# A change to a kernel

A Trainium2 kernel in raw Bass. Each change is traced through the code before it is run; then its result is given, and at the end why.

## The inputs

From the reference program:

~~~python
D_MODEL = 1024
BATCH = 1
SEQ = 1024
DEPTH = 1
CHUNK = 64
D_MIX = D_MODEL
A_WIDTH = 512
A_GROUPS = 4
A_GROUP_DIM = A_WIDTH // A_GROUPS
A_BLOCK = 128
B_HEADS = 8
B_HEAD_DIM = 64
B_WIDTH = B_HEADS * B_HEAD_DIM
B_KV_DIM = B_HEAD_DIM
IDX_HEADS = 8
IDX_DIM = 64
TOPK_MAX = 256
Q_BLOCK = 128
NORM_EPS = 1e-6
NEG = -1e30
IN_SIZES = (A_WIDTH, A_WIDTH, A_WIDTH,
            B_WIDTH, B_KV_DIM, B_KV_DIM, B_WIDTH,
            IDX_HEADS * IDX_DIM, IDX_DIM, IDX_HEADS)
D_IN = 3272
kernel_name = "hybrid_sgu_dsa_chunk_causal_block"
_drawn_inputs = setup_inputs
def setup_inputs(seed: int = 0) -> dict:
    key = jax.random.key(seed)
    ks = jax.random.split(key, 11)
    f32 = jnp.float32
    return {
        "x": jax.random.normal(ks[0], (BATCH, SEQ, D_MODEL), f32),
        "norm_gain": 1.0 + 0.02 * jax.random.normal(ks[1], (DEPTH, D_MODEL), f32),
        "w_in": jax.random.normal(ks[2], (DEPTH, D_MODEL, D_IN), f32) * D_MODEL ** -0.5,
        "sgu_norm_gain": 1.0 + 0.02 * jax.random.normal(ks[3], (DEPTH, A_WIDTH), f32),
        "sgu_w": jax.random.normal(ks[4], (DEPTH, A_GROUPS, A_BLOCK, A_BLOCK), f32) * A_BLOCK ** -0.5,
        "sgu_b": 1.0 + 0.1 * jax.random.normal(ks[5], (DEPTH, A_GROUPS, A_BLOCK), f32),
        "q_norm_gain": 1.0 + 0.02 * jax.random.normal(ks[6], (DEPTH, B_HEAD_DIM), f32),
        "k_norm_gain": 1.0 + 0.02 * jax.random.normal(ks[7], (DEPTH, B_HEAD_DIM), f32),
        "idx_k_norm_gain": 1.0 + 0.02 * jax.random.normal(ks[8], (DEPTH, IDX_DIM), f32),
        "branch_norm_gain": 1.0 + 0.02 * jax.random.normal(ks[9], (DEPTH, D_MIX), f32),
        "w_out": jax.random.normal(ks[10], (DEPTH, D_MIX, D_MODEL), f32) * D_MIX ** -0.5,
    }
def setup_inputs(seed=0):
    import zlib
    import numpy as np
    out = dict(_drawn_inputs(seed))
    spreads = {}
    factors = {'sgu_norm_gain': 8.0,
     'sgu_b': 2.994,
     'q_norm_gain': 8.0,
     'k_norm_gain': 8.0,
     'branch_norm_gain': 5.554}
    for name, (base, spread) in spreads.items():
        noise = np.random.default_rng([zlib.crc32(name.encode()), seed]).standard_normal(out[name].shape)
        drawn = base * np.exp(spread * noise) if base else spread * noise
        out[name] = __import__('jax').numpy.asarray(drawn.astype(out[name].dtype))
    for name, factor in factors.items():
        out[name] = (out[name] * factor).astype(out[name].dtype)
    return out
~~~

## The kernel

This version passes the check below. Parts that the changes do not touch are left out, as marked.

~~~python
from contextlib import ExitStack
import concourse.bass as bass
from concourse import mybir
F32 = mybir.dt.float32
F32R = mybir.dt.float32r
F16 = mybir.dt.float16
BF16 = mybir.dt.bfloat16
I32 = mybir.dt.int32
I8 = mybir.dt.int8
ALU = mybir.AluOpType
ACT = mybir.ActivationFunctionType
AX = mybir.AxisListType
P = 128
HALF = 64
BANK = 512
TOPK = 256
# ... lines 17 to 19 left out
def hybrid_block(nc, x, norm_gain, w_in, sgu_norm_gain, sgu_w, sgu_b, q_norm_gain, k_norm_gain,
                 idx_k_norm_gain, branch_norm_gain, w_out, out):
    _, S, D = x.shape
    T = S // P
    KB = D // P
    G = sgu_w.shape[1]
    H = 8
    DH = q_norm_gain.shape[1]
    A_W = G * P
    B_W = H * DH
    T0 = TOPK // P
# ... lines 31 to 40 left out
    KVI, IQ, BQ, AV, AU, AZ, BZ, O1, O2 = range(9)
    chunk_src = {IQ: o_iq, AV: o_av, AU: o_au, AZ: o_az, BZ: o_bz, BQ: o_bq}
    def unit(c, t):
        return t if c == KVI else T * c + t - T0
    UNITS = unit(BZ, T - 1) + 1
    def keys(t):
# ... lines 47 to 53 stand in the diff
    ctx = ExitStack()
    with ctx:
        def psum(name, shape):
            return ctx.enter_context(nc.psum_tensor(name, shape, F32))
# ... lines 58 to 62 left out
        def place(name, shape, dt, at=None):
# ... lines 64 to 66 left out
            where = top[0] if at is None else at
            if at is None:
# ... lines 69 to 71 left out
        w_hi = [place(f"w_hi{i}", [P, KB, BANK], F32R) for i in range(2)]
        w_lo = [place(f"w_lo{i}", [P, KB, BANK], F32R) for i in range(2)]
        NSTAGE = 3
        stage = place("stage", [P, NSTAGE, BANK], F32)
        mixT_hi = place("mixT_hi", [P, KB, P], F32R, at=top[0] - 4 * NSTAGE * BANK)
        ysq = place("ysq", [P, B_W], F32, at=top[0] - 4 * BANK)
# ... lines 78 to 100 left out
        res = [column(lo_f32, 7)] * (T - 1)
# ... lines 102 to 176 left out
        def out_bank(t, n):
            if t == T - 2 and n == 1:
                return ps_lg[1][:, 0:BANK]
            return ps_out[:, :] if t < T - 1 else ps_lg[0][:, BANK * n:BANK * (n + 1)]
# ... lines 181 to 273 left out
        m_lo_done = sem("m_lo_done")
        out_acc = sem("out_acc")
        out_ready = sem("out_ready")
        out_stored = sem("out_stored")
# ... lines 278 to 285 left out
        Q_AT, MIX_AT, YT_AT = 2, 6, (5, 1)
        for t in range(T):
            if t == 0:
                tp_plan.append(("q", 0))
            for h in range(H):
                if h == YT_AT[0]:
                    tp_plan.append(("y", t, 0))
                if h == YT_AT[1] and t > 0:
# ... lines 294 to 296 left out
                if h == Q_AT and t + 1 < T:
# ... lines 298 to 300 left out
        tp_slot = {key: n % 2 for n, key in enumerate(tp_plan)}
        STEPS_BZ = [3] * 8 + [2] * 4
        assert sum(STEPS_BZ) == KB * (T - FREE)
        last_units = {}
        for m in range(len(STEPS_BZ)):
# ... lines 306 to 312 stand in the diff
        def head_no(t, h):
            return H * t + h
        groups_before = {t: H * t + H * max(0, t - 4) for t in range(T + 1)}
# ... lines 316 to 320 left out
        def tp_release(key):
# ... lines 322 to 332 left out
            if kind == "m":
                return m_lo_done, 2 * key[1] + key[2] + 1
# ... lines 335 to 337 left out
        def w_block(n):
            c, k = divmod(n, KB)
            gain = (g_in if c < O1 else g_out)[:, k:k + 1]
            if c == KVI:
                return kvi_raw[:, k, :], gain, w_hi[0][:, k, 0:N0], w_lo[0][:, k, 0:N0]
            if c == O2:
# ... lines 344 to 348 left out
        def _(sp):
            def load_x(t):
                if t >= 4:
                    sp.wait_ge(xT_done, t - 3)
                    sp.wait_ge(ss_done, t - 3)
                sp.dma_start(x_in[:, t % 4, :], x[0, P * t:P * (t + 1), :]).then_inc(x_loaded[t % 4], 16)
            def load_w(c, k):
                c, k = c + k // KB, k % KB
                n = KB * (c - 1) + k
                if n >= NSTAGE:
                    sp.wait_ge(w_lo_done, KB + n - NSTAGE + 1)
# ... lines 360 to 363 left out
                sp.dma_start(stage[:, n % NSTAGE, :], src).then_inc(stage_loaded[n % NSTAGE], 16)
            def rows(t):
                return slice(P * t, P * (t + 1))
            def load_q(t):
                if t >= 2:
                    sp.wait_ge(qT_done, t - 1)
                sp.dma_start(q_in[t % 2][:, :], q_dram[rows(t), :]).then_inc(q_loaded[t % 2], 16)
            load_x(0)
            w_rows = w_in[0].rearrange("(k p) n -> p k n", p=P)
            for i in range(2):
                if i == 1:
                    load_x(1)
                half = slice(KB // 2 * i, KB // 2 * (i + 1))
                sp.dma_start(kvi_raw[:, half, 0:NKV], w_rows[:, half, o_bk:o_bk + NKV]).then_inc(kvi_loaded[i], 16)
                sp.dma_start(kvi_raw[:, half, NKV:N0], w_rows[:, half, o_ik:o_ik + NIK]).then_inc(kvi_loaded[i], 16)
# ... lines 379 to 382 left out
            with nc.allow_non_contiguous_dma(reason="gains as columns, a few KiB"):
                sp.dma_start(g_out[:, :], col(branch_norm_gain[0], P)).then_inc(consts_loaded, 16)
                sp.dma_start(bias_s[:, :], sgu_b[0].rearrange("g i -> i g")).then_inc(consts_loaded, 16)
            sp.dma_start(vg_row[:, :], sgu_norm_gain[0].partition_broadcast(P)).then_inc(consts_loaded, 16)
            sp.dma_start(sgu_raw[:, :, :], sgu_w[0].rearrange("g i j -> i g j")).then_inc(sgu_loaded, 16)
# ... lines 388 to 395 left out
            def store_z(t):
                sp.wait_ge(proj_evac, unit(BZ, t) + 1)
                sp.dma_start(z_dram[P * t:P * (t + 1), :],
                             nat[:, unit(BZ, t) % 2, :]).then_inc(z_stored[t % 2], 16)
            def store_q(t):
                sp.wait_ge(q_normed, t + 1)
# ... lines 402 to 410 left out
            for c in (AU, AZ, BZ):
                for k in range(NSTAGE - 1 if c == AU else 0, KB):
                    load_w(c, k)
                if c == AZ:
                    for i in range(2):
                        sp.wait_ge(q_stored[i], 16 * T // 2)
                    sp.wait_ge(vgain_done, T)
                    for t in range(2):
                        load_q(t)
            def load_z(t):
                if t >= 2:
                    sp.wait_ge(mixB_done, t - 1)
                sp.dma_start(z_in[t % 2], z_dram[rows(t), :].rearrange("p (k c) -> p k c", c=P)
                             ).then_inc(z_loaded[t % 2], 16)
            for t in range(T):
                if t == 0:
                    for k in range(NSTAGE):
                        load_w(O1, k)
                elif t + NSTAGE - 1 < KB:
                    load_w(O1, t + NSTAGE - 1)
# ... lines 431 to 436 left out
                if t == 6:
                    for k in range(KB):
                        sp.dma_start(last_raw[k], w_out[0, P * k:P * (k + 1), BANK:2 * BANK].rearrange(
# ... lines 440 to 442 left out
            def load_res(t):
                if t == T - 1:
                    sp.wait_ge(max_done, H * 5)
                elif t >= 1:
                    sp.wait_ge(out_stored, 16 * t)
                sp.dma_start(res[t], x[0, rows(t), :].rearrange("p (k c) -> p k c", c=P)
                             ).then_inc(*res_signal(t))
            def store_out(t):
                sp.wait_ge(out_ready, 2 * (t + 1))
                sp.dma_start(out[0, rows(t), :].rearrange("p (k c) -> p k c", c=P),
                             res[t]).then_inc(out_stored, 16)
            sp.wait_ge(proj_done, UNITS)
            load_res(0)
            for i in range(2):
                sp.wait_ge(z_stored[i], 16 * T // 2)
            for t in range(T + 2):
# ... lines 459 to 462 left out
                if 2 <= t < T + 1:
                    store_out(t - 2)
                if 1 <= t - 1 < T - 1:
                    load_res(t - 1)
                if t == T - 1:
                    load_res(T - 1)
            for n in range(2):
                sp.wait_ge(out_ready, 2 * T - 1 + n)
                sp.dma_start(out[0, rows(T - 1), BANK * n:BANK * (n + 1)].rearrange("p (k c) -> p k c", c=P),
                             res[T - 1][:, 4 * n:4 * n + 4, :]).then_inc(out_stored, 16)
            sp.wait_ge(out_stored, 16 * (T + 1))
        @block.gpsimd
        def _(pool):
            pool.memset(ident[:, :], 0.0).then_inc(setup_step, 1)
            pool.wait_ge(setup_step, 1)
            pool.affine_select(out=ident[:, :], in_=ident[:, :], compare_op=ALU.not_equal, fill=1.0, base=0,
                               pattern=[[-1, P]], channel_multiplier=1).then_inc(ident_ready, 1)
# ... lines 480 to 485 left out
            def rstd_rows(t):
                pool.wait_ge(ss_done, t + 1)
                pool.tensor_scalar(rstd_x[:, t:t + 1], ss_x[:, t:t + 1], 1.0 / D, EPS, ALU.mult,
                                   ALU.add).then_inc(ms_ready, 1)
# ... lines 490 to 492 left out
            def k_rows(t):
                rows = kvi[:, t % 2, :]
                pool.wait_ge(proj_evac, unit(KVI, t) + 1)
                pool.tensor_copy(v_hl[:, t, 0:DH], rows[:, DH:NKV]).then_inc(kvi_used, 1)
                pool.tensor_scalar(idx_w[:, t, :], rows[:, NKV + DH:N0], IDX_SCALE, 1.0,
                                   ALU.mult, ALU.mult).then_inc(kvi_used, 1)
                pool.wait_ge(kvi_used, 3 * t + 1)
                pool.tensor_tensor(v_hl[:, t, DH:2 * DH], rows[:, DH:NKV], v_hl[:, t, 0:DH].bitcast(F32),
                                   ALU.subtract).then_inc(kvi_used, 1)
                pool.wait_ge(kstat_done, 2 * (t + 1))
                pool.tensor_scalar(krstd[:, t % 2, :], kstat[:, t % 2, 1:3], EPS, 1.0,
                                   ALU.add, ALU.mult).then_inc(kms_ready, 1)
# ... lines 505 to 516 left out
            def av(t):
                pool.wait_ge(vstat_done, t + 1)
                pool.tensor_scalar(vrstd[:, :], vstat[:, :, 1], EPS, 1.0, ALU.add, ALU.mult).then_inc(veps_done, 1)
# ... lines 520 to 522 left out
                rows = nat[:, unit(AV, t) % 2, :]
                for g in range(G):
                    cols = rows[:, P * g:P * (g + 1)]
                    last = pool.tensor_scalar(cols, cols, vstat[:, g, 0:1], vrstd[:, g:g + 1], ALU.subtract,
                                              ALU.mult)
                last.then_inc(vhat_done, 1)
                pool.wait_ge(vhat_done, t + 1)
                pool.tensor_tensor(rows, rows, vg_row[:, :], ALU.mult).then_inc(vgain_done, 1)
# ... lines 531 to 535 left out
            def au_r(t):
                pool.wait_ge(ya_ms_done, t + 1)
                pool.tensor_scalar(ya_r[:, t, :], ya_ms[:, t, :], EPS, 1.0, ALU.add, ALU.mult).then_inc(ya_eps_done, 1)
# ... lines 539 to 541 left out
                for g in range(G):
                    cols = y_a[:, t, P * g:P * (g + 1)]
                    last = pool.tensor_scalar(cols, cols, ya_r[:, t, g:g + 1], 1.0, ALU.mult, ALU.mult)
                last.then_inc(ya_normed, 1)
# ... lines 546 to 550 left out
            def bq(t):
# ... lines 552 to 554 left out
                pool.tensor_scalar(qr[:, :], qss[:, :], 1.0 / DH, EPS, ALU.mult, ALU.add).then_inc(q_step, 1)
# ... lines 556 to 571 left out
            pool.tensor_tensor(succ[:, SPLIT:T], cand[:, SPLIT:T], delta[:, SPLIT:T],
                               ALU.add).then_inc(succ_ready, 1)
            def finish_b(t):
# ... lines 575 to 587 left out
                pool.tensor_tensor(yr[:, :], yss[:, :], den_eps[:, :], ALU.add).then_inc(y_step, 1)
# ... lines 589 to 599 left out
            def last_w(k):
                raw, gain, hi, lo = w_block(KB * O2 + k)
                pool.wait_ge(w_hi_done, KB * O2 + k + 1)
# ... lines 603 to 611 left out
        def _(act):
# ... lines 613 to 618 left out
            def hi_w(n):
                c, k = divmod(n, KB)
                if c == KVI:
                    if n == 0:
                        act.wait_ge(g_in_loaded, 16)
                    if k % (KB // 2) == 0:
                        act.wait_ge(kvi_loaded[k // (KB // 2)], 32)
                elif c == O2:
                    act.wait_ge(last_w_loaded[k // 4], 64)
                else:
                    m = n - KB
                    act.wait_ge(stage_loaded[m % NSTAGE], 16 * (m // NSTAGE + 1))
                if n == KB * O1:
                    act.wait_ge(consts_loaded, CONSTS)
                if k == 0 and c >= 2:
                    act.wait_ge(proj_done, T if c == 2 else unit(c - 1, 0))
                raw, gain, hi, _ = w_block(n)
                act.activation(hi, raw, ACT.Copy, scale=gain).then_inc(w_hi_done, 1)
# ... lines 637 to 655 left out
            def hi_k(t):
                act.wait_ge(kT_done, t + 1)
                if t == 0:
                    act.wait_ge(consts_loaded, CONSTS)
                slot = ps_tp[tp_slot[("k", t)]]
                act.activation(k_hh[:, P * t:P * (t + 1)], slot[:, 0:P], ACT.Copy,
                               scale=gk[:, 0:1]).then_inc(k_hi_done, 1)
                act.activation(ki_hh[:, P * t:P * (t + 1)], slot[:, P:2 * P], ACT.Copy,
                               scale=gik[:, 0:1]).then_inc(k_hi_done, 1)
            hi_x(0)
            for k in range(KB):
                hi_w(k)
            hi_x(1)
            square_x(0)
            square_x(1)
            for t in range(T):
                evac_kvi(t)
# ... lines 673 to 684 stand in the diff
                AU: lambda t: (ya_done, t + 1),
                AZ: lambda t: (mixA_done, t + 1),
                BZ: lambda t: (z_stored[t % 2], 16 * (t // 2 + 1)),
                BQ: lambda t: (q_stored[t % 2], 16 * (t // 2 + 1)),
            }
            order = [(IQ, t) for t in range(T0, T)] + [(c, t) for c in (BQ, AV, AU, AZ, BZ) for t in range(T)]
            func = {IQ: ACT.Copy, AV: ACT.Gelu_apprx_tanh, AU: ACT.Gelu_apprx_tanh, AZ: ACT.Silu,
                    BZ: ACT.Silu, BQ: ACT.Copy}
            def evac(c, t):
                u = unit(c, t)
                act.wait_ge(proj_done, u + 1)
                i = order.index((c, t))
# ... lines 697 to 708 left out
            def tanh_z(t):
                u = unit(BZ, t)
                act.wait_ge(proj_done, u + 1)
                act.wait_ge(half_rstd_ready, 1)
                act.wait_ge(z_stored[t % 2], 16 * (t // 2))
                act.activation(nat[:, u % 2, :], ps_proj[u % 2][:, :], ACT.Tanh,
                               scale=half_rstd[:, t:t + 1]).then_inc(z_tanh, 1)
# ... lines 716 to 749 left out
            def w_and(c, t):
                hi_w(KB * (c + 1) + t)
# ... lines 752 to 760 left out
            def hi_q(t):
# ... lines 762 to 764 left out
                for odd in range(2):
                    half = slice(HALF * odd, HALF * (odd + 1))
                    act.activation(q_stack[t % 2][0:HALF, odd:H:2, :],
                                   ps_tp[tp_slot[("q", t)]][half, :].rearrange("p (h s) -> p h s", h=H // 2),
                                   ACT.Copy, scale=gq[half, 0:1]).then_inc(q_hi_done, 1)
# ... lines 770 to 789 left out
            def exps(t, h):
# ... lines 791 to 794 left out
                rows = probs[m % 2][:, 0:t + 1, :]
# ... lines 796 to 798 left out
            def hi_pT(t, h):
                m = head_no(t, h)
                for g in range(1 + (t >= 4)):
                    blocks = slice(4 * g, min(t + 1, 4 * g + 4))
# ... lines 803 to 808 left out
                    if g == 0 and m == 4 * H + 2:
                        act.wait_ge(w_lo_done, KB * (O2 + 1))
                    act.copy(probsT(xT_hi, m)[:, blocks, 0:P],
                             ps_tp[tp_slot[("p", t, h, g)]][:, 0:P * nb].rearrange("p (b s) -> p b s", b=nb)
                             ).then_inc(pT_hi_done, 1)
            def copy_yT(t, half):
                n = 2 * t + half
# ... lines 816 to 819 left out
            def y_square(t):
# ... lines 821 to 823 left out
                else:
                    act.wait_ge(w_lo_done, KB * O1 + 6)
                act.activation(ysq[:, :].rearrange("p (k c) -> p k c", c=P), yb[t % 2], ACT.Square,
                               scale=DH ** -0.5).then_inc(y_sq, 1)
            def hi_mix(t):
                for g in range(2):
                    if t == 0 and g == 0:
                        act.wait_ge(w_lo_done, KB * O2)
                    elif t == T - 1 and g == 1 or 0 < t < T - 1:
                        act.wait_ge(out_acc, 2 * t)
# ... lines 834 to 838 left out
            w_and(BZ, TANH_FROM)
            for t in range(T):
                for h in range(H):
# ... lines 842 to 844 left out
                    if h == Q_AT and t + 1 < T:
                        hi_q(t + 1)
                    if h == 0 and t > 0:
                        copy_yT(t - 1, 1)
                    if h == 4:
                        copy_yT(t, 0)
# ... lines 851 to 862 stand in the diff
            hi_mix(T - 1)
        @block.tensor
        def _(pe):
# ... lines 866 to 872 left out
            def xT(t):
# ... lines 874 to 876 left out
                for k in range(KB):
                    mm = pe.transpose(ps_lg[t % 2][:, P * k:P * (k + 1)], x_in[:, t % 4, P * k:P * (k + 1)],
                                      ident[:, :])
                mm.then_inc(xT_done, 1)
            def project(c, t, between=lambda k: None):
                for k in range(KB):
                    between(k)
                    project_block(c, t, k)
            def project_block(c, t, k):
                u = unit(c, t)
                n = N0 if c == KVI else BANK
# ... lines 888 to 892 left out
                if t == (T0 if c == IQ else 0):
                    pe.wait_ge(w_lo_done, KB * c + k + 1)
                hi, lo = w_hi[c % 2], w_lo[c % 2]
                rows = slice(P * t, P * (t + 1))
                for i, (a, b) in enumerate(((xT_hi, hi), (xT_lo, hi), (xT_hi, lo))):
                    mm = pe.matmul(ps_proj[u % 2][:, 0:n], a[:, k, rows], b[:, k, 0:n],
                                   start=(k == 0 and i == 0), stop=(k == KB - 1 and i == 2))
                if k == KB - 1:
                    mm.then_inc(proj_done, 1)
            def kT(t):
                bank = tp(("k", t))
                for i in range(2):
                    pe.wait_ge(khat_done, 2 * t + i + 1)
                    mm = pe.transpose(bank[:, P * i:P * (i + 1)],
                                      khat[:, i, :, :].rearrange("p a d -> p (a d)"), ident[:, :])
                mm.then_inc(kT_done, 1)
            def four_pairs(bank, rows):
                for j in range(H // 2):
                    mm = pe.transpose(bank[:, P * j:P * (j + 1)], rows[:, P * j:P * (j + 1)], ident[:, :])
                return mm
            def qiT(t):
                pe.wait_ge(proj_evac, unit(IQ, t) + 1)
                four_pairs(tp(("qi", t)), nat[:, unit(IQ, t) % 2, :]).then_inc(qiT_done, 1)
            def dot_keys(bank, stack, h, hh, ll, n):
                for a in range(0, n, BANK):
                    b = min(n, a + BANK)
                    pe.matmul(bank[:, a:b], stack[:, h, :], hh[:, a:b], start=True, stop=False)
                    mm = pe.matmul(bank[:, a:b], stack[:, h, :], ll[:, a:b], start=False, stop=True)
                return mm
# ... lines 922 to 928 left out
                    pe.wait_ge(relu_done, m - 1)
                dot_keys(ps_lg[m % 2], qi_stack[t % 2], h, ki_hh, ki_ll, keys(t)).then_inc(logits_done, 1)
            def index(t):
# ... lines 932 to 938 stand in the diff
                for _ in range(n):
                    pe.transpose(ps_tp[0][:, 0:P], ident[:, :], ident[:, :])
            pe.wait_ge(ident_ready, 1)
            keep_busy(WARM_0)
            xT(0)
            keep_busy(WARM_1)
            xT(1)
            for t in range(T):
# ... lines 947 to 957 stand in the diff
                    kT(T - 1)
                    pe.wait_ge(sgu_loaded, 16)
                    bank = tp(("w", 0))
                    for g in range(G):
                        mm = pe.transpose(bank[:, P * g:P * (g + 1)], sgu_raw[:, g, :], ident[:, :])
                    mm.then_inc(sguT_done, 1)
            def sgu(t):
# ... lines 965 to 967 left out
                for g in range(G):
                    mm = pe.matmul(bank[:, P * g:P * (g + 1)], wT_sgu[:, g, :],
                                   nat[:, unit(AV, t) % 2, P * g:P * (g + 1)], start=True, stop=True)
                mm.then_inc(sgu_done, 1)
            for t in range(T):
                if t < 2:
                    project(BQ, t, index(T - 2 + t))
                else:
                    project(BQ, t)
            for t in range(T):
                project(AV, t)
                if t > 1:
                    sgu(t - 2)
            for t in range(T):
                project(AU, t)
# ... lines 983 to 994 left out
            def pT(t, h):
                m = head_no(t, h)
                pe.wait_ge(exp_done, m + 1)
                for g in range(1 + (t >= 4)):
                    bank = tp(("p", t, h, g))
                    for b in range(4 * g, min(t + 1, 4 * g + 4)):
                        mm = pe.transpose(bank[:, P * (b % 4):P * (b % 4 + 1)], probs[m % 2][:, b, :],
                                          ident[:, :])
                    mm.then_inc(pT_done, 1)
            def pv(j):
# ... lines 1005 to 1010 left out
                out_cols = slice(2 * P * (j % 2), 2 * P * (j % 2 + 1))
                for b in range(t + 1):
                    for i, part in enumerate((xT_hi, xT_lo)):
                        mm = pe.matmul(pv_bank(j // 2)[:, out_cols], v_hl[:, b, :],
                                       probsT(part, 2 * j)[:, b, :], start=(b == 0 and i == 0),
                                       stop=(b == t and i == 1))
                mm.then_inc(pv_done, 1)
            def turn_y(t, half):
                n = 2 * t + half
                pe.wait_ge(yT_copied, n + 1)
                bank = tp(("y", t, half))
                for h in range(4):
                    mm = pe.transpose(bank[:, P * h:P * (h + 1)], yT[:, h, :], ident[:, :])
                mm.then_inc(yT_done, 1)
            def mT(t, g):
                if g == 1:
                    pe.wait_ge(mixB_done, t + 1)
                bank = tp(("m", t, g))
                for j in range(4):
                    rows = y_a[:, t, P * j:P * (j + 1)] if g == 0 else yb[t % 2][:, j, :]
                    mm = pe.transpose(bank[:, P * j:P * (j + 1)], rows, ident[:, :])
                mm.then_inc(mT_done, 1)
            def out_block(t, n, k):
                hi, lo = w_hi[(O1 + n) % 2], w_lo[(O1 + n) % 2]
                for i, (a, b) in enumerate(((mixT_hi, hi), (mixT_lo, hi), (mixT_hi, lo))):
                    mm = pe.matmul(out_bank(t, n), a[:, k, :], b[:, k, :],
                                   start=(k == 0 and i == 0), stop=(k == KB - 1 and i == 2))
                return mm
            def out_steps(t):
                for n in range(2):
                    for k in range(KB):
                        if k == 0:
                            pe.wait_ge(m_lo_done, 2 * t + 2)
                            if t == T - 2 and n == 1:
                                pe.wait_ge(max_done, T * H)
                            elif 2 * t + n > 0:
                                pe.wait_ge(out_ready, 2 * t + n)
                        if t == 0:
                            pe.wait_ge(w_lo_done, KB * (O1 + n) + k + 1)
                            if n == 0 and k == 0:
                                pe.wait_ge(proj_evac, UNITS)
                        mm = out_block(t, n, k)
                        if k == KB - 1:
                            mm.then_inc(out_acc, 1)
                        yield
            for t in range(T):
                project(AZ, t)
            for t in range(FREE):
                if t == 2:
                    qT(0)
                project(BZ, t)
            def last_projections():
                for t in range(FREE, T):
                    for k in range(KB):
                        project_block(BZ, t, k)
                        yield
            pe.wait_ge(act_counted, (T - SPLIT) * 32)
# ... lines 1068 to 1074 stand in the diff
                for h in range(H):
                    m = head_no(t, h)
                    if h == Q_AT and t + 1 < T:
                        qT(t + 1)
# ... lines 1079 to 1089 stand in the diff
                        mT(t - 1, 1)
                        pending = out_steps(t - 1)
                    if m % 2 == 0 and m > 0:
                        pv(m // 2 - 1)
# ... lines 1094 to 1096 left out
            for _ in range(LAST_PV_BEHIND):
                next(pending)
            pv(T * H // 2 - 1)
            left = 2 * KB - STEPS[7] - LAST_PV_BEHIND
            for i in range(left):
                if i == 2:
                    turn_y(T - 1, 1)
                if i == left - 4:
                    mT(T - 1, 0)
                next(pending)
            mT(T - 1, 1)
            for blocks in (range(4), range(4, KB)):
                for n in range(2):
                    for k in blocks:
                        pe.wait_ge(m_lo_done, 2 * T - 1 + (k >= 4))
                        last = out_block(T - 1, n, k)
                    if k == KB - 1:
                        last.then_inc(out_acc, 1)
        @block.vector
        def _(dve):
            steps = [0]
            def then(ins):
                steps[0] += 1
                ins.then_inc(dve_step, 1)
                dve.wait_ge(dve_step, steps[0])
            def lo_x(t):
                dve.wait_ge(x_hi_done, t + 1)
                rows = slice(P * t, P * (t + 1))
                dve.tensor_tensor(xT_lo[:, :, rows], ps_lg[t % 2][:, :].rearrange("p (k s) -> p k s", k=KB),
                                  xT_hi[:, :, rows].bitcast(F32), ALU.subtract).then_inc(x_lo_done, 1)
            def k_stats(t):
                rows = kvi[:, t % 2, :]
# ... lines 1129 to 1131 left out
                then(dve.bn_stats(bn6[:, 0, :], rows[:, NKV:NKV + DH]))
                dve.bn_aggr(kstat[:, t % 2, 0:2], bn6[:, 0, :]).then_inc(kstat_done, 1)
                dve.tensor_tensor_reduce(bn_tmp, rows[:, 0:DH], rows[:, 0:DH], 1.0 / DH, 0.0, ALU.mult,
                                         ALU.add, kstat[:, t % 2, 2:3]).then_inc(kstat_done, 1)
            def k_norm(t):
                rows = kvi[:, t % 2, :]
# ... lines 1138 to 1141 left out
                dve.tensor_scalar(khat[:, 0, :, :], twice(rows[:, 0:DH]), krstd[:, t % 2, 1:2], None,
                                  ALU.mult).then_inc(khat_done, 1)
                dve.tensor_scalar(khat[:, 1, :, :], twice(rows[:, NKV:NKV + DH]), kstat[:, t % 2, 0:1],
                                  krstd[:, t % 2, 0:1], ALU.subtract, ALU.mult).then_inc(khat_done, 1)
            def lo_k(t):
                dve.wait_ge(k_hi_done, 2 * (t + 1))
                bank = ps_tp[tp_slot[("k", t)]]
                cols = slice(P * t, P * (t + 1))
                dve.scalar_tensor_tensor(out=k_ll[:, cols], in0=bank[:, 0:P], scalar=gk[:, 0:1],
                                         in1=k_hh[:, cols].bitcast(F32), op0=ALU.mult, op1=ALU.subtract)
                dve.scalar_tensor_tensor(out=ki_ll[:, cols], in0=bank[:, P:2 * P], scalar=gik[:, 0:1],
                                         in1=ki_hh[:, cols].bitcast(F32), op0=ALU.mult,
                                         op1=ALU.subtract).then_inc(k_lo_done, 1)
# ... lines 1155 to 1160 left out
            def lo_w(n):
                raw, gain, hi, lo = w_block(n)
                dve.wait_ge(w_hi_done, n + 1)
                dve.scalar_tensor_tensor(out=lo, in0=raw, scalar=gain, in1=hi.bitcast(F32), op0=ALU.mult,
                                         op1=ALU.subtract).then_inc(w_lo_done, 1)
            lo_x(0)
            for k in range(KB):
                lo_w(k)
            lo_x(1)
            for t in range(T):
                if t == 1:
                    dve.wait_ge(consts_loaded, CONSTS)
                k_stats(t)
# ... lines 1174 to 1185 stand in the diff
                    bank = ps_tp[tp_slot[("qi", t)]][HALF * odd:HALF * (odd + 1), :]
                    dve.tensor_tensor(qi_stack[t % 2][HALF:P, odd:H:2, :],
                                      bank.rearrange("p (h s) -> p h s", h=H // 2),
                                      qi_stack[t % 2][0:HALF, odd:H:2, :].bitcast(F32),
                                      ALU.subtract).then_inc(qi_lo_done, 1)
            def sum_heads(t, n):
                row = score[:, sc_off[t]:sc_off[t] + keys(t)]
                for h in range(H):
                    if h == 2 and t + 1 < T:
                        lo_qi(t + 1)
                    if h == 4:
                        lo_w(n)
# ... lines 1198 to 1203 left out
                    else:
                        dve.wait_ge(score_acc, m)
                        dve.scalar_tensor_tensor(out=row, in0=r, scalar=idx_w[:, t, h:h + 1], in1=row,
                                                 op0=ALU.mult, op1=ALU.add).then_inc(score_acc, 1)
                dve.wait_ge(score_acc, H * (t - T0 + 1))
                then(dve.memset(row[0:HALF, keys(t) - HALF:keys(t)], NEG))
            for t in range(T0, T):
                if t == T0:
                    lo_k(T - 1)
# ... lines 1213 to 1219 left out
                else:
                    lo_w(KB * BQ + 2 * (t - T0))
                    lo_w(KB * BQ + 2 * (t - T0) + 1)
# ... lines 1223 to 1252 left out
            def step_last(b):
                dve.wait_ge(act_counted, (T - SPLIT) * (32 - b))
                for i, t in enumerate(range(SPLIT, T)):
                    last = too_few(b, sign_sum[:, i:i + 1], delta[:, t:t + 1], keys(t) - 2.0 * TOPK + 1.0,
                                   ALU.is_gt)
                then(last)
                settle(b, slice(SPLIT, T)).then_inc(cand_ready, 1)
                dve.wait_ge(cand_ready, 33 - b)
            def after_ties():
                last = slice(SPLIT, T)
# ... lines 1263 to 1271 left out
            def select(t):
# ... lines 1273 to 1292 left out
                dve.scalar_tensor_tensor(out=row, in0=gt[:, 0:n], scalar=-NEG, in1=negdist[:, S - n:S],
                                         op0=ALU.mult, op1=ALU.add).then_inc(mask_ready, 1)
            def av_stats(t):
                rows = nat[:, unit(AV, t) % 2, :]
                dve.wait_ge(proj_evac, unit(AV, t) + 1)
                for g in range(G):
                    last = dve.bn_stats(bn6[:, g, :], rows[:, P * g:P * (g + 1)])
# ... lines 1300 to 1302 left out
                for g in range(G):
                    last = dve.bn_aggr(vstat[:, g, :], bn6[:, g, :])
                last.then_inc(vstat_done, 1)
            def gate(t):
                dve.wait_ge(sgu_done, t + 1)
                dve.tensor_tensor(y_a[:, t, :].rearrange("p (g c) -> p g c", g=G),
                                  ps_tp[tp_slot[("sgu", t)]][:, :].rearrange("p (g c) -> p g c", g=G),
                                  bias_s[:, :].unsqueeze(2).broadcast_to([P, G, P]),
                                  ALU.add).then_inc(gate_ready, 1)
            def ya_square(t):
                dve.wait_ge(ya_done, t + 1)
                for g in range(G):
                    cols = y_a[:, t, P * g:P * (g + 1)]
                    last = dve.tensor_tensor_reduce(ya_tmp[:, g, :], cols, cols, 1.0 / P, 0.0, ALU.mult, ALU.add,
                                                    ya_ms[:, t, g:g + 1])
                last.then_inc(ya_ms_done, 1)
            def q_norm(t):
                heads = nat[:, unit(BQ, t) % 2, :].rearrange("p (h d) -> p h d", h=H)
                dve.wait_ge(proj_evac, unit(BQ, t) + 1)
                dve.wait_ge(q_step, 3 * t + 3)
                dve.tensor_tensor(heads, heads, qr[:, :].unsqueeze(2).broadcast_to([P, H, DH]),
                                  ALU.mult).then_inc(q_normed, 1)
            def q_sums(t):
# ... lines 1326 to 1328 left out
                dve.tensor_reduce(qss[:, :], q_sq_tmp.rearrange("p (h d) -> p h d", h=H), AX.X,
                                  ALU.add).then_inc(q_ss, 1)
            work = {"first": list(range(31, -1, -1)), "last": list(range(31, -1, -1)),
                    "tiles": list(range(T0, T))}
            LATE = 4
            def lo_q(t):
                for odd in range(2):
                    dve.wait_ge(q_hi_done, 2 * t + odd + 1)
                    half = slice(HALF * odd, HALF * (odd + 1))
                    dve.scalar_tensor_tensor(
                        out=q_stack[t % 2][HALF:P, odd:H:2, :],
                        in0=ps_tp[tp_slot[("q", t)]][half, :].rearrange("p (h s) -> p h s", h=H // 2),
                        scalar=gq[half, 0:1], in1=q_stack[t % 2][0:HALF, odd:H:2, :].bitcast(F32),
                        op0=ALU.mult, op1=ALU.subtract).then_inc(q_lo_done, 1)
            def background(first, last):
                if first and work["first"]:
                    step_first(work["first"].pop(0))
                if last and work["last"]:
                    step_last(work["last"].pop(0))
                    if not work["last"]:
                        dve.tensor_scalar(delta[:, SPLIT:T], cand[:, SPLIT:T], 31, 1, ALU.arith_shift_right,
                                          ALU.bitwise_or).then_inc(succ_wanted, 1)
                if not work["first"] and work["tiles"][0] < LATE:
                    for _ in select(work["tiles"].pop(0)):
                        pass
            for t in range(T):
                if t == 0:
                    sum_heads(T - 2, KB * AV)
                    then(dve.memset(cand[:, :].bitcast(F32), 0.0))
# ... lines 1358 to 1366 stand in the diff
            for t in range(T):
                av_stats(t)
                lo_w(KB * AU + t)
                if t > 1:
                    gate(t - 2)
                background(True, True)
            for t in range(T):
                if t < 2:
                    gate(T - 2 + t)
                lo_w(KB * AZ + t)
                if t > 0:
                    ya_square(t - 1)
                background(True, True)
            for t in range(T):
                if t == 0:
                    ya_square(T - 1)
                lo_w(KB * BZ + t)
                background(True, True)
            for t in range(TANH_FROM - 1):
                lo_w(KB * O1 + t)
                background(True, True)
            while work["last"] or work["tiles"][0] < LATE:
                background(True, True)
# ... lines 1390 to 1400 left out
            def twice_silu(t):
                u = unit(BZ, t)
                rows = nat[:, u % 2, :]
                dve.wait_ge(z_tanh, t - TANH_FROM + 1)
                dve.scalar_tensor_tensor(out=rows, in0=rows, scalar=1.0, in1=ps_proj[u % 2][:, :],
                                         op0=ALU.add, op1=ALU.mult).then_inc(proj_evac, 1)
            def bias_max(t, h):
# ... lines 1408 to 1417 left out
                blocks = lambda v: v.rearrange("p (b s) -> p b s", s=P)
# ... lines 1419 to 1421 left out
            def lo_pT(t, h):
                m = head_no(t, h)
                for g in range(1 + (t >= 4)):
                    blocks = slice(4 * g, min(t + 1, 4 * g + 4))
# ... lines 1426 to 1432 left out
            def y_rows(t, half):
# ... lines 1434 to 1436 left out
                rows = yb[t % 2][:, 2 * half:2 * half + 2, :].rearrange("p k (a d) -> p k a d", d=DH)
                dve.wait_ge(yT_done, n + 1)
                parts = ps_tp[tp_slot[("y", t, half)]][:, :].rearrange("p (k a i d) -> p k a d i", a=2, i=2, d=DH)
                dve.tensor_reduce(rows, parts, AX.X, ALU.add).then_inc(y_half, 1)
            def y_sums(t):
                dve.wait_ge(y_sq, t + 1)
                dve.tensor_reduce(yss[:, :], ysq[:, :].rearrange("p (h d) -> p h d", h=H), AX.X,
                                  ALU.add).then_inc(y_ss, 1)
            def lo_mix(t, g):
                dve.wait_ge(m_hi_done, 2 * t + g + 1)
                part = slice(4 * g, 4 * (g + 1))
                dve.tensor_tensor(mixT_lo[:, part, :],
                                  ps_tp[tp_slot[("m", t, g)]][:, :].rearrange("p (k s) -> p k s", k=4),
                                  mixT_hi[:, part, :].bitcast(F32), ALU.subtract).then_inc(m_lo_done, 1)
            def add_res(t, n):
                dve.wait_ge(out_acc, 2 * t + n + 1)
                if n == 0:
                    if t < T - 1:
                        dve.wait_ge(res_loaded, 16 * (t + 1))
                    else:
                        dve.wait_ge(last_res_loaded, 16)
                half = res[t][:, 4 * n:4 * n + 4, :]
                dve.tensor_tensor(half, out_bank(t, n).rearrange("p (k c) -> p k c", c=P), half,
                                  ALU.add).then_inc(out_ready, 1)
            for _ in range(3):
# ... lines 1462 to 1466 left out
            twice_silu(TANH_FROM)
            next(late)
            next(late)
            for t in range(T):
                for h in range(H):
                    m = head_no(t, h)
                    if h == YT_AT[0]:
                        y_rows(t, 0)
                    if h == YT_AT[1] and t > 0:
                        y_rows(t - 1, 1)
                    if h == 1 and t > 1:
                        add_res(t - 2, 0)
                    if h == 6 and t > 1:
                        add_res(t - 2, 1)
# ... lines 1481 to 1486 stand in the diff
                        if t < 4:
                            bias_max(*divmod(m + 2, H))
# ... lines 1489 to 1503 stand in the diff
                        next(late, None)
            y_rows(T - 1, 1)
            y_sums(T - 1)
            add_res(T - 2, 0)
            lo_mix(T - 1, 0)
            add_res(T - 2, 1)
            lo_mix(T - 1, 1)
            add_res(T - 1, 0)
            add_res(T - 1, 1)
_INS = ["x", "norm_gain", "w_in", "sgu_norm_gain", "sgu_w", "sgu_b", "q_norm_gain", "k_norm_gain",
        "idx_k_norm_gain", "branch_norm_gain", "w_out"]
_OUTS = [((1, 1024, 1024), "float32")]
def kernel(**inputs):
    import numpy as _np
    import concourse.bacc as _bacc
# ... lines 1519 to 1526 left out
    for i, (shape, dtype) in enumerate(_OUTS):
# ... lines 1528 to 1533 left out
~~~

## The check

Each version is built for the chip and then run in the instruction-level simulator with its race detector on. The run must end, and the outputs must be finite and agree with the reference within bounds. A version can fail by a data race, a semaphore race, a deadlock, NaN or inf, wrong values, a read of memory that it has not written, or a refusal by the build. The simulator fills memory that was never written with NaN and refuses most reads of bytes that still belong to an earlier tile.

## Change 1, to the kernel above

~~~diff
--- before.py
+++ after.py
@@ -47,7 +47,7 @@
         return P * (t + 1)
     WARM_0, WARM_1 = 14, 20
     ROUNDS_FROM = 2
-    IQ_W_BEHIND = 2
+    IQ_W_BEHIND = 1
     SPLIT = 5
     sc_off = {t: sum(keys(s) for s in range(T0, t)) for t in range(T0, T)}
     SC_COLS = sum(keys(t) for t in range(T0, T))
@@ -306,7 +306,7 @@
             for n in range(sum(STEPS_BZ[:m]), sum(STEPS_BZ[:m + 1])):
                 if n % KB == KB - 1:
                     last_units[m] = FREE + n // KB
-        W_FROM = len(STEPS_BZ)
+        W_AT = (14, 14, 15, 16, 17, 18, 19, 20)
         BY_POOL = 6
         def pv_bank(n):
             return ps_lg[1][:, BANK:2 * BANK] if n < 2 * EARLY else ps_pv[:, :]
@@ -673,12 +673,13 @@
                 if t + 2 < T:
                     hi_x(t + 2)
                     square_x(t + 2)
-                if t > 0:
+                if 0 < t < T - 1:
                     hi_k(t - 1)
                 if t >= IQ_W_BEHIND:
                     hi_w(KB + t - IQ_W_BEHIND)
             for k in range(KB - IQ_W_BEHIND, KB):
                 hi_w(KB + k)
+            hi_k(T - 2)
             nat_free = {
                 IQ: lambda t: (qiT_done, t - T0 + 1),
                 AV: lambda t: (sgu_done, t + 1),
@@ -851,12 +852,13 @@
                     hi_pT(t, h)
                     if m + 1 < T * H:
                         exps(*divmod(m + 1, H))
-                    if m in last_units:
-                        tanh_z(last_units[m])
-                        w_and(BZ, last_units[m])
-                    if W_FROM <= m < W_FROM + KB:
-                        hi_w(KB * O2 + m - W_FROM)
-                    if h == 2 and t > 0:
+                    if m - 1 in last_units:
+                        tanh_z(last_units[m - 1])
+                        w_and(BZ, last_units[m - 1])
+                    for k in range(KB):
+                        if W_AT[k] == m:
+                            hi_w(KB * O2 + k)
+                    if h == YT_AT[1] and t > 0:
                         y_square(t - 1)
             copy_yT(T - 1, 1)
             y_square(T - 1)
@@ -932,7 +934,7 @@
                 def between(k):
                     if T0 <= t:
                         logit(t, k)
-                    if k == 2 and t + 1 < T:
+                    if k == (2 if t <= T0 else 1) and t + 1 < T:
                         qiT(t + 1)
                 return between
             def keep_busy(n):
@@ -947,11 +949,14 @@
                 project(KVI, t)
                 if t + 2 < T:
                     xT(t + 2)
-                if t > 0:
+                if 0 < t < T - 1:
                     kT(t - 1)
+            def late_keys(k):
+                if k == 2:
+                    kT(T - 2)
             for t in range(T0, T):
                 if t == T0:
-                    project(IQ, t)
+                    project(IQ, t, late_keys)
                 else:
                     project(IQ, t, index(t - 2))
                 if t == T0:
@@ -1068,7 +1073,7 @@
             scores(0, 0)
             scores(0, 1)
             LAST_PV_BEHIND = 3
-            STEPS = {7: 3, 0: 3, 1: 2, 2: 2, 3: 2, 4: 2, 5: 1, 6: 1}
+            STEPS = {7: 3, 0: 3, 1: 2, 2: 2, 3: 2, 4: 1, 5: 2, 6: 1}
             assert sum(STEPS.values()) == 2 * KB
             pending = last_projections()
             for t in range(T):
@@ -1079,11 +1084,15 @@
                     steps = STEPS[h]
                     if m < 8 + MIX_AT:
                         steps = STEPS_BZ[m] if m < len(STEPS_BZ) else 0
-                    for _ in range(steps):
+                    for i in range(steps):
+                        if i == 1 and h == YT_AT[0]:
+                            turn_y(t, 0)
+                        if i == 1 and h == YT_AT[1] and t > 0:
+                            turn_y(t - 1, 1)
                         next(pending, None)
-                    if h == YT_AT[0]:
+                    if steps < 2 and h == YT_AT[0]:
                         turn_y(t, 0)
-                    if h == YT_AT[1] and t > 0:
+                    if steps < 2 and h == YT_AT[1] and t > 0:
                         turn_y(t - 1, 1)
                     if h == MIX_AT and t > 0:
                         mT(t - 1, 0)
@@ -1174,12 +1183,13 @@
                 if t + 2 < T:
                     lo_x(t + 2)
                 k_norm(t)
-                if t > 0:
+                if 0 < t < T - 1:
                     lo_k(t - 1)
                 if t >= IQ_W_BEHIND:
                     lo_w(KB + t - IQ_W_BEHIND)
             for k in range(KB - IQ_W_BEHIND, KB):
                 lo_w(KB + k)
+            lo_k(T - 2)
             def lo_qi(t):
                 for odd in range(2):
                     dve.wait_ge(qi_hi_done, 2 * (t - T0) + odd + 1)
@@ -1358,9 +1368,14 @@
                 if t == 1:
                     sum_heads(T - 1, KB * AV + 1)
                     dve.memset(delta[:, T - 1:T], 0).then_inc(cand_ready, 1)
+                if t == 1:
+                    background(True, False)
+                    q_norm(0)
                 if t >= 2:
                     lo_w(KB * AV + t)
                 q_sums(t)
+                if t == 0:
+                    continue
                 background(True, False)
                 q_norm(t)
                 background(False, t >= ROUNDS_FROM)
@@ -1481,6 +1496,8 @@
                     if h == MIX_AT and t > 0:
                         lo_mix(t - 1, 0)
                         lo_mix(t - 1, 1)
+                    if h == Q_AT and t > 0:
+                        y_sums(t - 1)
                     if h == Q_AT and t + 1 < T:
                         lo_q(t + 1)
                     if m + 2 < T * H:
@@ -1489,15 +1506,14 @@
                     lo_pT(t, h)
                     if t >= 4 and m + 2 < T * H:
                         bias_max(*divmod(m + 2, H))
-                    if m in last_units:
-                        twice_silu(last_units[m])
-                        lo_w(KB * O1 + last_units[m])
-                    if h == 2 and t > 0:
-                        y_sums(t - 1)
-                    if W_FROM + BY_POOL <= m < W_FROM + KB:
-                        if m == W_FROM + BY_POOL:
+                    u = last_units.get(m - 1 - (t == 1))
+                    if u is not None:
+                        twice_silu(u)
+                        lo_w(KB * O1 + u)
+                    if m in W_AT[BY_POOL:]:
+                        if m == W_AT[BY_POOL]:
                             dve.wait_ge(w_lo_done, KB * O2 + BY_POOL)
-                        lo_w(KB * O2 + m - W_FROM)
+                        lo_w(KB * O2 + W_AT.index(m))
                     if m < 2:
                         lo_w(KB * O1 + TANH_FROM - 1 + m)
                     if h in LATE_AT[min(t, 2)]:
~~~

### Trace

1. Hunks in order.
   - `IQ_W_BEHIND` 2→1.
   - `W_FROM` is replaced by `W_AT` (14,14,15,…,20).
   - ACT: `hi_k(T-2)` moves behind the IQ weights; `tanh_z`/`w_and` move one head later; O2 weights follow `W_AT`; `y_square` moves from h=2 to h=1.
   - PE: `qiT(t+1)` at k=1 for t>2; `kT(T-2)` inside `project(IQ, T0)` at k=2; `STEPS` 4 and 5 swapped; `turn_y` between two steps.
   - DVE: `lo_k(T-2)` later; `q_norm(0)` behind `sum_heads(T-1)`; `y_sums` earlier within h=2; `twice_silu` one or two heads later; O2 lows follow `W_AT`.

2. Single `khat`: does `k_norm(7)` wait for a transpose that is now too late? Take the strictest case, where it needs `kT_done` ≥ 7, the increment of `kT(6)`.
   - PE reaches `kT(6)` after IQ blocks 0 and 1, which wait for `w_lo_done` 9 and 10.
   - By DVE trip t=6, `lo_w(KB + t - 1)` has run for 8..13, so the count is 14.
   - `kT(6)` needs `khat_done` 14, given by `k_norm(6)`. Bank "k",6 follows "k",4 by parity, and `lo_k(4)` runs at trip 5.
   - No cycle.

3. Next, `kT(7)`, then "w".
   - `kT(7)` needs `k_norm(7)`, and its slot needs `lo_k(5)` at trip 6.
   - "w" needs the slot of "k",6, freed by `lo_k(6)`. That follows `lo_w(15)`, ACT `hi_w(15)` and the load with m=7, which waits for `w_lo_done` 13.
   - ACT and DVE both place tile 6 after weight 15 and before tile 7. The transpose order k6, k7, w is unchanged, so the `tp_slot` parities hold.

4. `IQ_W_BEHIND=1`: at t=1 ACT wants stage load 0, at t=7 load 6.
   - Load n waits for `KB+n-2`. For n=6 that is 12, reached by `lo_w(11)` at DVE trip 4.
   - The SP order of these loads is in left-out lines. By ACT trip t, `hi_x(t+2)` and `square_x(t+2)` are done, so `load_x` up to t+6 is not blocked.
   - Weights 8..15 are each produced once: 7 in the loop and 1 behind it.

5. `qiT(t+1)` at k=1, run with t=6 inside `project(BQ, 0)`.
   - It waits for `proj_evac` of IQ 7, whose projection has just ended. Logits (6,0) and (6,1) have been issued.
   - A cycle would need ACT to want logit (6,2) before evacuating IQ 7. The ACT order is not printed; nothing shown asks for it.
   - The slot of "qi",5 is freed by `lo_qi(5)`, in `sum_heads(4)` at h=2, whose logits were issued during `project(IQ, 6)`. Closed as far as printed.

6. BQ on DVE: trip 0 is now `sum_heads(6)`, memset, `q_sums(0)`. Trip 1 is `sum_heads(7)`, memset of `delta`, `background`, `q_norm(0)`, `q_sums(1)`, `background`, `q_norm(1)`.
   - `qss` and `qr` are single buffers. `q_norm(0)` waits for `q_step` 3 and reads `qr` before `q_sums(1)` overwrites `qss`.
   - The background count is the same; the dropped call had both flags False.

7. Can `q_norm(0)` behind `sum_heads(7)` lock up?
   - `sum_heads(7)` contains `lo_w(KB*AV+1)`, which needs SP to load AV 1. If SP stood at `store_q(0)` (waits `q_normed` 1) before that load, this would be a cycle.
   - The store lines are hidden, but AU begins at `NSTAGE - 1 if c == AU`, so two AU loads were already issued. Running two blocks ahead, AV 0 and 1 precede `store_q(0)`.
   - On ACT, `evac(BQ, 2)` waits for `q_stored[0]`. `relu(7,·)` must come earlier: `relu_done, m - 1` inside `project(BQ, 1)` already forces relus up to (7,5) before `proj_done` of BQ 1. The last two are in unseen lines.

8. `last_units`, with FREE=4 (32 = 8·(8−FREE)): {2:4, 5:5, 7:6, 11:7}.
   - ACT acts at m=3, 6, 8, 12.
   - DVE key `m - 1 - (t == 1)`: m=3→2, m=6→5, m=9→7, m=13→11. m=8 gives 6, absent. Each unit occurs once, in order, after its tanh.
   - PE starts unit 5 at m=2 (needs evac 3, before the loop), unit 6 at m=5 (DVE m=3) and unit 7 at m=8 (DVE m=6). No wait points forward.

9. Are the `ps_proj` banks reused while the later `twice_silu` reads them?
   - `ps_out` waits for `proj_evac, UNITS`, first at m=15; unit 7 is evacuated at m=13.
   - `ps_pv` takes over when n ≥ 2·EARLY. With EARLY=1 that would be `pv(4)` at m=10, right behind `twice_silu(6)` at DVE m=9. If the bank is shared, only an explicit wait would order it, since `lo_pT(9)` signals first. EARLY, the declaration and the waits of `pv` are left out. With EARLY=2 the switch is at m=18 and harmless. This stays open.

10. O2 weights.
    - ACT `hi_w(64)` at m=14 waits for `proj_done` 54, reached at m=11.
    - PE `out_steps(0)`: m=15, 16, 17 take n=0. Then k=0,1 at m=18; 2,3 at 19; 4 at 20; 5,6 at 21; 7 at 22. The highs come at 14,14,15,16,17,18,19,20, always earlier.
    - DVE: `W_AT[6:]`=(19,20), `.index` gives 6 and 7. The wait for 70 needs high 69, from ACT m=18.
    - `w_lo_done` has both Pool and DVE as incrementers. `lo_w(63)` is at DVE m=13 and high 64 at ACT m=14, the same one-step spacing as 11 and 12 before. The new spacing is no tighter.

11. Is the stage space reused safely?
    - `ysq` is stage slot 2, last used by block n=53, weight 61. `y_square(0)` waits for `KB*O1+6`=62; DVE gives it at m=6, and ACT asks at m=9.
    - `hi_mix(0)` waits for 64, given at DVE m=13.

12. `y_square(t-1)` at ACT h=1 needs `y_rows(t-1, 1)`, the first DVE work of h=1.
    - That waits for `turn_y(t-1, 1)`, issued by PE between the two steps of h=1, after `copy_yT` at h=0.
    - `y_sums(t-1)` at h=2 follows on DVE. For `yss`, the previous reader finished before `lo_mix(t-2, 1)`, via `mixB_done`.
    - `add_res(t-2, 0)` at h=1 needs PE's second step, which waits for nothing from it. Closed.

13. `STEPS`: 3+3+2+2+2+1+2+1=16.
    - n=0 ends at h=1, n=1 at h=6, before `mT`.
    - Each `turn_y` is issued once: m=5 inside, m=9 inside, m=13 has 0 steps so outside, later ones inside.
    - It writes a tp bank, so the open accumulation in another bank keeps its `has_written` bits; the Trainium skill's PSUM page limits the clearing to one bank × quadrant.

14. Weighing: every printed wait is met by earlier work, and no count is lost or doubled. The riskiest access is `twice_silu(6)` reading its `ps_proj` bank at m=9 against the first `ps_pv` use, whose guard is unseen; the `ps_out` use is closed by `pe.wait_ge(proj_evac, UNITS)`. The delayed `q_norm(0)` is second. Forecast: a pass, with a PSUM race or a hang as the residual risk.

Verdict before the run: it passes the check (chance of passing: 77 in 100).

### Result

The version passed the check. It also gave the right result on a Trainium2 chip.

## Why change 1 passed

A near version deadlocked:

~~~text
DeadlockException: Deadlock detected!
simulate(): machine quiescent with 20 timeline(s) still parked — deadlock:
  Core 0: DVE is stuck at I-7279 (TensorScalarPtr, kernel.py:1174): w_hi_done (Sem117) is 71 and must be >= 72. Everything found on this core that adds to it has run; ACT I-1806 (Activation, kernel.py:636) is the last in program order.
  Core 0: ACT is stuck at I-1812 (EventSemaphore, just before kernel.py:836): out_acc (Sem203) is 1 and must be >= 2. PE I-4441 (Matmult, kernel.py:1040) would add 1, but comes 2 instructions after I-4439, where PE is stuck; 15 more instructi
~~~

From that version to this one (the hunks that bear on the fault; 4 others are left out):

~~~diff
--- before.py
+++ after.py
@@ -856,6 +856,7 @@
                         tanh_z(last_units[m - 1])
                         w_and(BZ, last_units[m - 1])
-                    if m in W_AT:
-                        hi_w(KB * O2 + W_AT.index(m))
+                    for k in range(KB):
+                        if W_AT[k] == m:
+                            hi_w(KB * O2 + k)
                     if h == YT_AT[1] and t > 0:
                         y_square(t - 1)
~~~

The easiest place to break is the repeated 14 in `W_AT = (14, 14, 15, 16, 17, 18, 19, 20)`. Two O2 weights must get their high half on ACT at m=14. The passing code walks every k: `for k in range(KB):` with `if W_AT[k] == m:`. This issues `hi_w(64)` and `hi_w(65)` at m=14 and brings `w_hi_done` to 72.

The near version had `if m in W_AT:` and `hi_w(KB * O2 + W_AT.index(m))`. `index(14)` returns 0 only, so `hi_w(65)` was never issued and seven increments followed 64. The message shows this: `w_hi_done` "is 71 and must be >= 72", with everything that adds to it already run. DVE is stuck in `lo_w(71)`, whose `dve.wait_ge(w_hi_done, n + 1)` asks for 72. PE then likely waits for `w_lo_done` 72 before block n=1, k=7 of tile 0. So `out_acc` stays 1 and ACT's `hi_mix(1)` waits for 2.

The rule comes from the code and the message: the counter needs one increment per weight. DVE may keep `W_AT.index(m)`, because it runs only for `W_AT[BY_POOL:]`, which is (19, 20), and each value occurs once. The highs at m = 14, 14, 15, 16, 17, 18, 19, 20 precede PE's uses at 18, 18, 19, 19, 20, 21, 21, 22.

The trace in hindsight. Step 10 decided it: it lists the highs at "14,14,15,16,17,18,19,20" and compares them with PE's uses. It does not quote `if W_AT[k] == m:` or say that an `index` lookup would drop the second 14, so the risk is closed by count and not by its line. Steps 4, 5, 7, 9 and 10 rest in part on left-out lines; step 7 infers the SP order from `NSTAGE - 1 if c == AU`. The simulator pass settles the doubts about a hang behind `q_norm(0)` and about a race over the `ps_pv` bank for the simulator only. The chip run gave the right result, but it does not show which guard orders that bank.

To carry over. When a schedule becomes a table of positions that may repeat, count the issues per entry: a membership test with `index` drops the second of two equal entries, and the completion count ends one short.
